# A change to a kernel

A Trainium2 kernel in Tile. Each change is traced through the code before it is run; then its result is given, and at the end why.

## The inputs

From the reference program:

~~~python
D_MODEL = 1024
BATCH = 1
SEQ = 512
DEPTH = 1
GRID_W = 64
CTX_LEN = 256
D_CONV = 1024
CONV_WIDTH = 31
N_HEADS = 8
QK_NOPE = 128
QK_ROPE = 64
V_DIM = 128
Q_LORA = 384
KV_LORA = 256
ROPE_THETA = 10000.0
Q_BLOCK = 128
ATTN_SCALE = (QK_NOPE + QK_ROPE) ** -0.5
D_FF = ((8 * D_MODEL // 3 + 255) // 256) * 256
EPS = 1e-6
_OFF_Q = 2 * D_CONV
_OFF_KV = _OFF_Q + Q_LORA
_OFF_KR = _OFF_KV + KV_LORA
_OFF_GATE = _OFF_KR + QK_ROPE
D_IN = _OFF_GATE + 2 * D_MODEL
kernel_name = "hybrid_conformer_mla_dit_block"
_first_inputs = setup_inputs
_narrow_inputs = setup_inputs
~~~

The reference program's inputs, by name, type and shape:

~~~text
x: float32 [1, 512, 1024]
c: float32 [1, 1024]
ctx: float32 [1, 256, 1024]
c_ctx: float32 [1024]
w_mod: float32 [1, 1024, 6144]
b_mod: float32 [1, 6144]
g_mix: float32 [1, 1024]
g_ffn: float32 [1, 1024]
w_in: float32 [1, 1024, 4800]
g_q: float32 [1, 384]
g_kv: float32 [1, 256]
w_uq: float32 [1, 384, 1536]
w_ukv: float32 [1, 256, 2048]
w_o_mla: float32 [1, 1024, 1024]
w_dw: float32 [1, 31, 1024]
b_dw: float32 [1, 1024]
ln_g: float32 [1, 1024]
ln_b: float32 [1, 1024]
w_pw: float32 [1, 1024, 1024]
w_out: float32 [1, 1024, 1024]
w_13: float32 [1, 1024, 5632]
w_2: float32 [1, 2816, 1024]
g_final: float32 [1024]
~~~

## The kernel

This version passes the check below.

~~~python
import itertools
from contextlib import ExitStack, contextmanager
import numpy as np
import concourse.bass as bass
import concourse.tile as tile
from concourse import mybir
from concourse._compat import with_exitstack
F32 = mybir.dt.float32
F32R = mybir.dt.float32r
AF = mybir.ActivationFunctionType
ALU = mybir.AluOpType
AX = mybir.AxisListType
ET = mybir.EngineType
PSUM = bass.MemoryType.PSUM
P = 128
D = 1024
KD = D // P
S = 512
C = 256
H = 8
TAPS = 31
PAD = TAPS // 2
FF = 2816
KF = FF // P
EPS = 1e-6
TAPS_LATER = 3000
WB = 512
GA = 4
CA = (0, 2, 3, 3, 3, 3, 3, 3)
CB = (6, 5, 5, 5, 5, 5, 5, 8)
G1 = (1, 3, 3, 3, 3, 3, 3, 3)
POOL_LO = (1, 2, 3)
G2 = (6, 5)
NB0 = 2
NB1 = 7
W_BUFS = 6
CQ = 4
CONV1 = 18
LO_P = (1, 1, 0)
WK_AT = (1, 4)
MODS = (3, 3, 3)
MCOLS = (2, 4, 7)
POOL_TAPS = (31, 0, 31, 0, 31, 0, 31, 0)
PE_KC = (2, 2, 2, 2, 2, 2, 2, 2)
WARM = (34, 9, 3)
SCALE = (128 + 64) ** -0.5
VEC = {}
_off = 0
for _n, _w in (("c", 8), ("cc", 8), ("b_mod", 48), ("g_mix", 8), ("g_ffn", 8), ("g_q", 3), ("g_kv", 2),
               ("b_dw", 8), ("ln_g", 8), ("ln_b", 8), ("g_final", 8), ("w_dw", 8 * TAPS)):
    VEC[_n] = (_off, _off + _w)
    _off += _w
NVEC = _off
@with_exitstack
def block_kernel(ctx: ExitStack, tc: tile.TileContext, I, out):
    nc = tc.nc
    pe, act, dve, pool, sp = nc.tensor, nc.scalar, nc.vector, nc.gpsimd, nc.sync
    cp = ctx.enter_context(tc.tile_pool(name="cp", bufs=1))
    wp = ctx.enter_context(tc.tile_pool(name="wp", bufs=3))
    ap = ctx.enter_context(tc.tile_pool(name="ap", bufs=60))
    tp = ctx.enter_context(tc.tile_pool(name="tp", bufs=3))
    sm = ctx.enter_context(tc.tile_pool(name="sm", bufs=4))
    bp = ctx.enter_context(tc.tile_pool(name="bp", bufs=4))
    pp = ctx.enter_context(tc.tile_pool(name="pp", bufs=1, space=PSUM))
    count = [0]
    def nm(s):
        count[0] += 1
        return f"{s}{count[0]}"
    @contextmanager
    def later(offset):
        tc.cur_priority += offset
        yield
        tc.cur_priority -= offset
    def slot(dt=F32, n=512):
        return ap.tile([P, n], dt, tag="act", name=nm("a"))
    def temp(n=512, dt=F32):
        return tp.tile([P, n], dt, tag="tmp", name=nm("t"))
    def small(n, tag="sm"):
        return sm.tile([P, n], F32, tag=f"{tag}{n}", name=nm("s"))
    def pair():
        return (bp.tile([P, 512], F32R, tag="ph", name=nm("ph"), bufs=3),
                bp.tile([P, 512], F32R, tag="pl", name=nm("pl"), bufs=3))
    def split_scaled(src, hi, lo):
        act.activation(hi, src, AF.Copy, scale=SCALE)
        dve.scalar_tensor_tensor(out=lo, in0=src, scalar=SCALE, in1=hi.bitcast(F32), op0=ALU.mult, op1=ALU.subtract)
    def split(src, hi, lo):
        act.copy(hi, src)
        dve.tensor_tensor(out=lo, in0=src, in1=hi.bitcast(F32), op=ALU.subtract)
    def load_w(src, n=1024):
        raw = wp.tile([P, n], F32, tag="wr", name=nm("wr"))
        sp.dma_start(out=raw, in_=src)
        return raw
    def w_slots(n):
        return tuple([wp.tile([P, WB], F32R, tag=t, name=nm(t), bufs=W_BUFS)[:, 0:min(WB, n - a)] for a in range(0, n, WB)]
                     for t in ("wh", "wl"))
    def wc(tiles, o, n=P):
        return tiles[o // WB][:, o % WB:o % WB + n]
    def w_hi(w, raw):
        for i, h in enumerate(w[0]):
            act.copy(h, raw[:, i * WB:i * WB + h.shape[-1]])
    def w_lo(w, raw, eng=None):
        for i, (h, l) in enumerate(zip(*w)):
            (eng or dve).tensor_tensor(out=l, in0=raw[:, i * WB:i * WB + h.shape[-1]], in1=h.bitcast(F32), op=ALU.subtract)
    def split_w(raw, n=1024, eng=None):
        w = w_slots(n)
        w_hi(w, raw)
        w_lo(w, raw, eng)
        return w
    def wtile(src, n=1024):
        return split_w(load_w(src, n), n)
    def mm3(ps, wh, wl, ah, al, first, last):
        pe.matmul(ps, lhsT=wh, rhs=ah, start=first, stop=False)
        pe.matmul(ps, lhsT=wh, rhs=al, start=False, stop=False)
        pe.matmul(ps, lhsT=wl, rhs=ah, start=False, stop=last)
    def gemm(ps, w, acts, sl=slice(None)):
        wh, wl = w
        n = len(acts)
        for k, (ah, al) in enumerate(acts):
            mm3(ps, wc(wh, k * P), wc(wl, k * P), ah[:, sl], al[:, sl], k == 0, k == n - 1)
    vec = cp.tile([P, NVEC], F32, name="vec")
    sp.dma_start(out=vec, in_=I["vec"])
    cst = cp.tile([P, 1152], F32, name="cst")
    ident, cos_t, sin_t = cst[:, 0:128], cst[:, 128:640], cst[:, 640:1152]
    stackr = cp.tile([P, 512], F32R, name="stackr")
    def v(name, i=None, n=1):
        a, b = VEC[name]
        return vec[:, a:b] if i is None else vec[:, a + i:a + i + n]
    ones = cp.tile([P, P], F32, name="ones")
    dve.memset(ones, 1.0)
    mhalf = cp.tile([P, 4], F32, name="mhalf")
    dve.memset(mhalf, -0.5)
    sc = cp.tile([P, 16], F32, name="sc")
    act.activation(sc, vec[:, 0:16], AF.Silu)
    bm1 = cp.tile([P, 16], F32, name="bm1")
    dve.tensor_scalar(out=bm1[:, 0:8], in0=v("b_mod", 8, 8), scalar1=1.0, scalar2=None, op0=ALU.add)
    dve.tensor_scalar(out=bm1[:, 8:16], in0=v("b_mod", 32, 8), scalar1=1.0, scalar2=None, op0=ALU.add)
    wdw = cp.tile([P, KD * TAPS], F32, name="wdw")
    dve.tensor_scalar(out=wdw, in0=v("w_dw"), scalar1=0.5, scalar2=None, op0=ALU.mult)
    modc = cp.tile([P, 32], F32, name="modc")
    def rstd_cols(ps, n, nb):
        var = small(nb, "var")
        dve.tensor_scalar(out=var, in0=ps, scalar1=1.0 / n, scalar2=EPS, op0=ALU.mult, op1=ALU.add)
        r = small(nb, "rst")
        pool.tensor_tensor(out=r, in0=var, in1=mhalf[:, 0:nb], op=ALU.pow)
        return r
    def spread(r, nb, psp):
        dg = temp(nb * P)
        dve.tensor_tensor(
            out=dg.rearrange("p (b j) -> p b j", b=nb),
            in0=ident.unsqueeze(1).to_broadcast([P, nb, P]),
            in1=r.unsqueeze(2).to_broadcast([P, nb, P]), op=ALU.mult)
        bc = psp(nb * P)
        pe.matmul(bc, lhsT=ones, rhs=dg, start=True, stop=True)
        return bc
    def colsum(ps, sq, nb, first, last):
        for b in range(nb):
            pe.matmul(ps[:, b:b + 1], lhsT=sq[:, b * P:(b + 1) * P], rhs=ones[:, 0:1],
                      start=first and b == 0, stop=last and b == nb - 1)
    def ps_x(n=512):
        return pp.tile([P, 512], F32, tag="x", name=nm("px"), bufs=4)[:, 0:n]
    def ps_s():
        return pp.tile([P, 1024], F32, tag="s", name=nm("ps"), bufs=2)
    hx = [(slot(F32R), slot(F32R)) for _ in range(KD)]
    def wide():
        return bp.tile([P, 768], F32, tag="p", name=nm("p"))
    def mod_steps(c, after, acc):
        acc += [slot(), slot()]
        for kc in range(8):
            for e in range(2):
                md = wide()[:, 0:512]
                dve.tensor_copy(out=md[:, 0:1], in_=after[:, 0:1])
                sp.dma_start(out=md, in_=I["w_mod25"][c, kc, :, e * 512:e * 512 + 512])
                if kc:
                    dve.scalar_tensor_tensor(out=acc[e], in0=md, scalar=sc[:, kc:kc + 1], in1=acc[e], op0=ALU.mult, op1=ALU.add)
                else:
                    dve.tensor_scalar(out=acc[e], in0=md, scalar1=sc[:, kc:kc + 1], scalar2=None, op0=ALU.mult)
                yield
    def mod_chunk(c, after):
        acc = []
        pump(mod_steps(c, after, acc), 99)
        return acc
    def mod_cols(c, acc):
        ps = ps_x(8)
        for i in range(8):
            pe.matmul(ps[:, i:i + 1], lhsT=acc[i // 4][:, (i % 4) * P:(i % 4 + 1) * P], rhs=ones[:, 0:1], start=True, stop=True)
        col = modc[:, c * 8:c * 8 + 8]
        dve.tensor_tensor(out=col, in0=ps, in1=bm1[:, 8:16] if c == 2 else v("b_mod", 16 + c * 8, 8), op=ALU.add)
        if c == 0:
            dve.tensor_scalar(out=col, in0=col, scalar1=0.5, scalar2=None, op0=ALU.mult)
        elif c == 2:
            dve.tensor_tensor(out=col, in0=col, in1=v("g_ffn", 0, 8), op=ALU.mult)
    xs, mods, wq, hcs, mcs = [], [], [], [], []
    def load_mod(k):
        t = [slot() for _ in range(4)]
        for j in range(4):
            sp.dma_start(out=t[j], in_=I["w_mod01"][k, :, 2 * j:2 * j + 2, :])
        mods.append(t)
        t = wide()
        sp.dma_start(out=t, in_=I["w_q"][k])
        wq.append(t)
    ab = (ps_s(), ps_s())
    accx = [ab[j // 2][:, (j % 2) * 512:(j % 2) * 512 + 512] for j in range(4)] + [ps_x(), ps_x()]
    tiny = ps_x
    def slab(k, kc):
        return mods[k][kc // 2][:, (kc % 2) * 256:(kc % 2) * 256 + 256]
    gm, sss = [], {}
    def gemv(k, a, b):
        if a == 0:
            gm.append(bp.tile([P, 512], F32, tag="ph", name=nm("gm"), bufs=3)[:, 0:256] if PE_KC[k] < 8 else None)
        for kc in range(a, min(b, 8 - PE_KC[k])):
            if kc == 0:
                dve.tensor_scalar(out=gm[k], in0=slab(k, kc), scalar1=sc[:, kc:kc + 1], scalar2=None, op0=ALU.mult)
            else:
                dve.scalar_tensor_tensor(out=gm[k], in0=slab(k, kc), scalar=sc[:, kc:kc + 1],
                                         in1=gm[k], op0=ALU.mult, op1=ALU.add)
    def mod_sum(k, m=None, n=0):
        ps = tiny(2)
        for j in range(2):
            ops = [(slab(k, kc), sc[:, kc:kc + 1]) for kc in range(8 - n, 8)]
            if m is not None:
                ops.append((m, ones[:, 0:1]))
            for i, (l, r) in enumerate(ops):
                pe.matmul(ps[:, j:j + 1], lhsT=l[:, j * P:(j + 1) * P], rhs=r, start=i == 0, stop=i == len(ops) - 1)
        return ps
    def warm(n):
        ps = tiny(P)
        for _ in range(n):
            pe.matmul(ps, lhsT=ones, rhs=ones, start=True, stop=True)
    def shift_scale(k, ps):
        ss = small(2, "ss")
        dve.tensor_scalar(out=ss[:, 0:1], in0=ps[:, 0:1], scalar1=v("b_mod", k), scalar2=None, op0=ALU.add)
        dve.tensor_scalar(out=ss[:, 1:2], in0=ps[:, 1:2], scalar1=bm1[:, k:k + 1], scalar2=v("g_mix", k),
                          op0=ALU.add, op1=ALU.mult)
        return ss
    def pump(it, n):
        for _ in range(n):
            if next(it, it) is it:
                break
    def ctx_steps():
        for k in range(KD):
            for kc in range(KD):
                act.activation(slab(k, kc), slab(k, kc), AF.Copy, scale=sc[:, 8 + kc:9 + kc])
                if kc == KD - 1:
                    ctx_sum(k)
                yield
    def ctx_sum(k):
        md = mods[k]
        for i, j in ((0, 1), (2, 3), (0, 2)):
            pool.tensor_tensor(out=md[i], in0=md[i], in1=md[j], op=ALU.add)
        if k % 2 == 0:
            mcs.append(slot())
        pool.tensor_tensor(out=mcs[-1][:, k % 2 * 256:k % 2 * 256 + 256], in0=md[0][:, 0:256], in1=md[0][:, 256:512], op=ALU.add)
    kva, qa, kvac, cw = [], [], [], []
    conv, o_t = [None] * KD, [None] * H
    def mm_steps(ps, w, acts):
        wh, wl = w
        n = len(acts)
        for k, (ah, al) in enumerate(acts):
            a_, b_ = wc(wh, k * P), wc(wl, k * P)
            for i, (l, r) in enumerate(((a_, ah), (a_, al), (b_, ah))):
                pe.matmul(ps, lhsT=l, rhs=r, start=k == 0 and i == 0, stop=k == n - 1 and i == 2)
                yield
    def conv_steps(i, wg=None, wa=None):
        u = bp.tile([P, S + 2 * PAD], F32, tag="u", name=nm("u"), bufs=4)
        yield u
        ps = ps_x()
        yield from mm_steps(ps, wg or wtile(I["w_in"][3 + KD + i]), hx)
        sg = temp()
        act.activation(sg, ps, AF.Tanh, scale=0.5)
        ps = ps_x()
        yield from mm_steps(ps, wa or wtile(I["w_in"][3 + i]), hx)
        pool.memset(u[:, 0:PAD], 0.0)
        pool.memset(u[:, PAD + S:], 0.0)
        dve.scalar_tensor_tensor(out=u[:, PAD:PAD + S], in0=sg, scalar=1.0, in1=ps, op0=ALU.add, op1=ALU.mult)
    def conv_taps(i, u):
        a = slot()
        conv[i] = a
        for j in range(TAPS):
            wcol = wdw[:, i * TAPS + j:i * TAPS + j + 1]
            on_pool = j >= TAPS - POOL_TAPS[i]
            if j == 0:
                (pool if on_pool else dve).tensor_scalar(
                    out=a, in0=u[:, 0:S], scalar1=wcol, scalar2=v("b_dw", i), op0=ALU.mult, op1=ALU.add)
            elif on_pool:
                t = bp.tile([P, S], F32, tag="tap", name=nm("tap"), bufs=1)
                pool.tensor_tensor(out=t, in0=u[:, j:j + S], in1=wcol.to_broadcast([P, S]), op=ALU.mult)
                pool.tensor_tensor(out=a, in0=a, in1=t, op=ALU.add)
            else:
                dve.scalar_tensor_tensor(out=a, in0=u[:, j:j + S], scalar=wcol, in1=a, op0=ALU.mult, op1=ALU.add)
    def evac(ps, n=512):
        h, l = slot(F32R), slot(F32R)
        split(ps, h, l)
        return h, l
    vt = {}
    def prep_v(wh, wl, g):
        tiles = []
        for j in range(3):
            ps = ps_x()
            for b in range(2):
                tb = 2 * j + b
                for k in range(2):
                    ah, al = kva[k] if tb < 4 else kvac[k]
                    o = (tb if tb < 4 else tb - 4) * P
                    dst = ps[:, b * 256:(b + 1) * 256]
                    rh, rl = wc(wh, k * 256, 256), wc(wl, k * 256, 256)
                    pe.matmul(dst, lhsT=ah[:, o:o + P], rhs=rh, start=k == 0, stop=False)
                    pe.matmul(dst, lhsT=ah[:, o:o + P], rhs=rl, start=False, stop=False)
                    pe.matmul(dst, lhsT=al[:, o:o + P], rhs=rh, start=False, stop=k == 1)
            tiles.append(evac(ps))
        vt[g] = tiles
    kt = {}
    def prep_kx(wh, wl, base):
        ps = ps_x()
        for k in range(2):
            o = base + k * P
            mm3(ps, wc(wh, o), wc(wl, o), kva[k][0], kva[k][1], k == 0, k == 1)
        return evac(ps)
    def prep_kc(wh, wl, base, h, kx):
        ps = ps_x(C)
        for k in range(2):
            o = base + k * P
            mm3(ps, wc(wh, o), wc(wl, o), kvac[k][0], kvac[k][1], k == 0, k == 1)
        kc = slot(F32R)
        split(ps, kc[:, 0:C], kc[:, C:2 * C])
        kt[h] = (kx, (kc[:, 0:C], kc[:, C:2 * C]))
    qn, qs = {}, {}
    def prep_qn(wh, wl, h):
        ps = ps_x()
        for k in range(3):
            mm3(ps, wc(wh, k * P), wc(wl, k * P), qa[k][0], qa[k][1], k == 0, k == 2)
        qn[h] = slot(F32R), slot(F32R)
        split_scaled(ps, *qn[h])
    def prep_qr(wh, wl):
        ps = ps_x()
        for k in range(3):
            o = 384 + k * P
            mm3(ps, wc(wh, o), wc(wl, o), qa[k][0], qa[k][1], k == 0, k == 2)
        return rope_split(rope_ts(ps))
    def rope_ts(ps):
        ts = []
        for tab in (cos_t, sin_t):
            t = temp()
            dve.tensor_tensor(out=t, in0=ps, in1=tab, op=ALU.mult)
            ts.append(t)
        return ts
    def rope_split(ts):
        o = []
        for t in ts:
            o.append(pair())
            split(t, *o[-1])
        return o
    def rope_sum(ps, terms, e):
        for i, hl in enumerate(terms):
            o = (2 * e + i) * P
            for j, x in enumerate(hl):
                pe.matmul(ps, lhsT=stackr[:, o:o + P], rhs=x, start=i + j == 0, stop=i + j == 2)
    def stack_q(h, terms):
        ps = ps_x()
        rope_sum(ps, terms, h % 2)
        t = slot(F32R)
        act.activation(t, ps, AF.Copy, scale=SCALE)
        dve.scalar_tensor_tensor(out=t[64:128, :], in0=ps[64:128, :], scalar=SCALE, in1=t[64:128, :].bitcast(F32),
                                 op0=ALU.mult, op1=ALU.subtract)
        qs[h] = t
    def prep(h):
        o = h % 2 * D
        n = 640 if o else D
        w = wtile(I["w_uq"][h // 2, :, o:o + n], n)
        if o:
            prep_qn(*w, h)
            kx = prep_kx(*w, n - 256)
            prep_kc(*w, n - 256, h, kx)
            return
        terms = prep_qr(*w)
        prep_qn(*w, h)
        kx = prep_kx(*w, n - 256)
        prep_kc(*w, n - 256, h, kx)
        stack_q(h, terms)
        prep_v(*wtile(I["w_uv"][h // 2], 512), h // 2)
        stack_q(h + 1, terms)
    def scores(h, qb):
        qh, ql = qn[h]
        (kxh, kxl), (kch, kcl) = kt[h]
        s = ps_s()
        q0 = qb * P
        for i, (l, rx_, rc_) in enumerate((
                (qh, kxh, kch), (qh, kxl, kcl), (ql, kxh, kch),
                (qs[h], krh, krc[:, 0:C]), (qs[h], krl, krc[:, C:2 * C]))):
            pe.matmul(s[:, 0:512], lhsT=l[:, q0:q0 + P], rhs=rx_, start=i == 0, stop=i == 4)
            pe.matmul(s[:, 512:768], lhsT=l[:, q0:q0 + P], rhs=rc_, start=i == 0, stop=i == 4)
        nmx = small(1, "nmx")
        dve.reduce_max(nmx, s[:, 0:768], axis=AX.X, negate=True)
        p = wide()
        den = small(1, "den")
        act.activation(p, s[:, 0:768], AF.Exp, bias=nmx, accum_out=den)
        r = small(1, "r")
        dve.reciprocal(r, den)
        act.activation(p, p, AF.Copy, scale=r)
        return p
    def attend(h, ps_):
        g, e = h // 2, h % 2
        po = ps_x()
        for kb in range(6):
            pt = ps_x()
            for qb in range(4):
                pe.transpose(pt[:, qb * P:(qb + 1) * P], ps_[qb][:, kb * P:(kb + 1) * P], ident)
            ph, pl = pair()
            split(pt, ph, pl)
            vh, vl = vt[g][kb // 2]
            o = (kb % 2) * 256 + e * P
            mm3(po, vh[:, o:o + P], vl[:, o:o + P], ph, pl, kb == 0, kb == 5)
        a = slot()
        act.copy(a, po)
        o_t[h] = a
    def gate_w(i, after=None):
        raw = wp.tile([P, D], F32, tag="wr", name=nm("wr"))
        if after is not None:
            act.copy(raw[:, 0:1], after[:, 0:1])
        sp.dma_start(out=raw, in_=I["w_in"][i])
        return split_w(raw)
    def gate(i, after=None, w=None):
        w = w or gate_w(i, after)
        ps = ps_x()
        gemm(ps, w, hx)
        t = slot()
        act.activation(t, ps, AF.Tanh, scale=0.5)
        return t
    sg_mla = [None] * KD
    def gate_mla(i, after=None, w=None):
        sg_mla[i] = gate(19 + KD + i, after, w)
    with tc.manual_schedule(engines={ET.PE, ET.DVE, ET.Activation, ET.Pool, ET.SP}):
        for k in range(KD):
            t = slot()
            sp.dma_start(out=t, in_=I["xT"][:, k, :])
            xs.append(t)
        load_mod(0)
        sp.dma_start(out=ident, in_=I["cst"][:, 0:128])
        load_mod(1)
        load_mod(2)
        load_mod(3)
        ssq = slot()
        for k in range(KD):
            sq = ssq if k == 0 else temp()
            act.activation(sq, xs[k], AF.Square)
            if k:
                dve.tensor_tensor(out=ssq, in0=ssq, in1=sq, op=ALU.add)
        warm(WARM[0])
        st = tiny(4)
        colsum(st, ssq, 4, True, True)
        warm(WARM[1])
        w = w_slots(768)
        w_hi(w, wq[0])
        gemv(0, 0, GA)
        r = rstd_cols(st, D, 4)
        w_lo(w, wq[0], pool)
        gemv(0, GA, 8)
        ps = mod_sum(0, gm[0], PE_KC[0])
        bc = spread(r, 4, tiny)
        warm(WARM[2])
        rx = slot()
        ctx_it = ctx_steps()
        for k in range(KD):
            nxt = k + 1 < KD
            if k + 4 < KD:
                load_mod(k + 4)
            if k == 1:
                cs = [slot() for _ in range(4)]
                for j in range(4):
                    sp.dma_start(out=cs[j], in_=I["ctxT"][:, j, :])
                ctxs = [cs[i // 2][:, (i % 2) * C:(i % 2) * C + C] for i in range(KD)]
            if k == 3:
                sp.dma_start(out=cst[:, 128:1152], in_=I["cst"][:, 128:1152])
                mats = slot()
                sp.dma_start(out=mats, in_=I["cst"][:, 1152:1664])
            if k == 4:
                load_c = [load_w(I["w_in"][3 + o]) for o in (KD, 0, KD + 1, 1)]
            pump(ctx_it, CA[k])
            if nxt:
                gemv(k + 1, 0, G1[k])
            ss = shift_scale(k, ps)
            if nxt:
                gemv(k + 1, G1[k], 3)
            hh, hl = hx[k]
            t = temp()
            dve.scalar_tensor_tensor(out=t, in0=xs[k], scalar=ss[:, 1:2], in1=rx if k else bc, op0=ALU.mult, op1=ALU.mult)
            act.activation(hh, t, AF.Identity, bias=ss[:, 0:1])
            if k == 0:
                act.copy(rx, bc)
            if nxt:
                w2 = w_slots(768)
                w_hi(w2, wq[k + 1])
                gemv(k + 1, 3, G2[k > 0])
            dve.scalar_tensor_tensor(out=hl, in0=t, scalar=ss[:, 0:1], in1=hh.bitcast(F32), op0=ALU.add, op1=ALU.subtract)
            if nxt:
                gemv(k + 1, G2[k > 0], 8)
            if nxt:
                w_lo(w2, wq[k + 1], pool if k + 1 in POOL_LO else dve)
            if k >= KD - 2:
                cw.append(split_w(load_c[k - KD + 2]))
            pump(ctx_it, CB[k])
            for j in range(6):
                pe.matmul(accx[j], lhsT=wc(w[0], j * P), rhs=hh, start=k == 0, stop=False)
            if nxt:
                ps = mod_sum(k + 1, gm[k + 1], PE_KC[k + 1])
            for j in range(6):
                pe.matmul(accx[j], lhsT=wc(w[1], j * P), rhs=hh, start=False, stop=False)
            for j in range(6):
                pe.matmul(accx[j], lhsT=wc(w[0], j * P), rhs=hl, start=False, stop=k == KD - 1)
            if nxt:
                w = w2
        def squares(srcs, n):
            o = []
            for p_ in srcs:
                sq = slot(n=n)
                act.activation(sq, p_, AF.Square)
                o.append(sq)
            return o
        def added(o):
            for sq in o[1:]:
                dve.tensor_tensor(out=o[0], in0=o[0], in1=sq, op=ALU.add)
            return o[0]
        def diag(r, n):
            dg = slot(n=n)
            dve.tensor_tensor(
                out=dg.rearrange("p (b j) -> p b j", b=n // P),
                in0=ident.unsqueeze(1).to_broadcast([P, n // P, P]),
                in1=r.unsqueeze(2).to_broadcast([P, n // P, P]), op=ALU.mult)
            return dg
        def bcast(dg, n):
            bc = tiny(n)
            pe.matmul(bc, lhsT=ones, rhs=dg, start=True, stop=True)
            o = slot(n=n)
            act.copy(o, bc)
            return o
        def latent_t(srcs, g, bc, dst, n):
            ts = []
            for i, s_ in enumerate(srcs):
                t = slot(n=n)
                dve.scalar_tensor_tensor(out=t, in0=s_, scalar=v(g, i), in1=bc, op0=ALU.mult, op1=ALU.mult)
                act.copy(dst[i][0], t)
                ts.append(t)
            return ts
        def latent_lo(ts, dst):
            for i, t in enumerate(ts):
                dve.tensor_tensor(out=dst[i][1], in0=t, in1=dst[i][0].bitcast(F32), op=ALU.subtract)
        for n_, lst in ((2, kva), (3, qa)):
            for _ in range(n_):
                lst.append((slot(F32R), slot(F32R)))
        krh, krl = slot(F32R), slot(F32R)
        krc = slot(F32R)
        for _ in range(2):
            h_ = slot(F32R)
            kvac.append((h_[:, 0:C], h_[:, C:2 * C]))
        def ctx_mods(a, b):
            for k in range(a, b):
                m = mcs[k // 2][:, k % 2 * 256:k % 2 * 256 + 256]
                for j in range(2):
                    pe.matmul(pm[:, j * 8 + k:j * 8 + k + 1], lhsT=m[:, j * P:(j + 1) * P], rhs=ones[:, 0:1], start=True, stop=True)
        misc = tiny()
        st_kv, st_q, st_c, st_c2, pm = misc[:, 0:4], misc[:, 4:8], misc[:, 8:10], misc[:, 10:12], misc[:, 16:32]
        steps = conv_steps(0, cw[0], cw[1])
        u0 = next(steps)
        pump(steps, 5)
        kq = squares(accx[2:4], S)
        qq = squares([accx[5], accx[0], accx[1]], S)
        q2 = slot()
        act.copy(q2, accx[5])
        colsum(st_kv, added(kq), 4, True, True)
        r_kv = rstd_cols(st_kv, 256, 4)
        qs_ = added(qq)
        tk = rope_ts(accx[4])
        dg_kv = diag(r_kv, S)
        tk = rope_split(tk)
        act.copy(stackr, mats)
        cw += [w_slots(D)]
        w_hi(cw[2], load_c[2])
        cq = squares(ctxs[:CQ], C)
        pump(steps, 6)
        colsum(st_q, qs_, 4, True, True)
        r_q = rstd_cols(st_q, 384, 4)
        pump(steps, 6)
        bc_kv = bcast(dg_kv, S)
        cq += squares(ctxs[CQ:], C)
        for sq in cq[1:]:
            pool.tensor_tensor(out=cq[0], in0=cq[0], in1=sq, op=ALU.add)
        dg_q = diag(r_q, S)
        rope_sum(accx[4], tk, 0)
        act.copy(krh, accx[4])
        dve.tensor_tensor(out=krl, in0=accx[4], in1=krh.bitcast(F32), op=ALU.subtract)
        pump(steps, 5)
        w_lo(cw[2], load_c[2])
        latent_lo(latent_t(accx[2:4], "g_kv", bc_kv, kva, S), kva)
        bc_q = bcast(dg_q, S)
        for k in range(0, KD, 2):
            ctx_mods(k, k + 2)
            pump(steps, 3)
        load_w8 = [load_w(I["w_in"][1]), load_w(I["w_in"][2]), load_w(I["w_uq"][0, :, 0:D]), load_w(I["w_in"][0]),
                   load_w(I["w_uv"][0], 512)]
        tq = latent_t([accx[0], accx[1], q2], "g_q", bc_q, qa, S)
        pump(steps, 2)
        colsum(st_c, cq[0], 2, True, True)
        r_c = rstd_cols(st_c, D, 2)
        ssc = small(16, "ssc")
        dve.tensor_tensor(out=ssc[:, 0:8], in0=pm[:, 0:8], in1=v("b_mod", 0, 8), op=ALU.add)
        dve.tensor_tensor(out=ssc[:, 8:16], in0=pm[:, 8:16], in1=bm1[:, 0:8], op=ALU.add)
        dve.tensor_tensor(out=ssc[:, 8:16], in0=ssc[:, 8:16], in1=v("g_mix", 0, 8), op=ALU.mult)
        dg_c = diag(r_c, C)
        latent_lo(tq, qa)
        cw += [split_w(load_c[3], D, pool if LO_P[0] else dve)]
        pump(steps, 10)
        rc = bcast(dg_c, C)
        pump(steps, 99)
        steps = conv_steps(1, cw[2], cw[3])
        u1 = next(steps)
        pump(steps, 24)
        ts, wk = [], []
        for k in range(KD + 1):
            if k < KD:
                t = temp(C)
                dve.scalar_tensor_tensor(out=t, in0=ctxs[k], scalar=ssc[:, 8 + k:9 + k], in1=rc, op0=ALU.mult, op1=ALU.mult)
                hc = slot(F32R)
                hcs.append((hc[:, 0:C], hc[:, C:2 * C]))
                act.activation(hcs[k][0], t, AF.Identity, bias=ssc[:, k:k + 1])
                ts.append(t)
            if k:
                dve.scalar_tensor_tensor(out=hcs[k - 1][1], in0=ts[k - 1], scalar=ssc[:, k - 1:k], in1=hcs[k - 1][0].bitcast(F32),
                                         op0=ALU.add, op1=ALU.subtract)
            if k in WK_AT:
                wk.append(split_w(load_w8[len(wk)], D, pool if LO_P[1 + len(wk)] else dve))
        pump(steps, CONV1)
        pkv = ps_x()
        for j in range(2):
            gemm(pkv[:, j * C:(j + 1) * C], wk[j], hcs)
        wu = split_w(load_w8[2])
        kq = squares([pkv[:, 0:C], pkv[:, C:2 * C]], C)
        pump(steps, 5)
        colsum(st_c2, added(kq), 2, True, True)
        r_c2 = rstd_cols(st_c2, 256, 2)
        wkr = split_w(load_w8[3])
        dg_c = diag(r_c2, C)
        pump(steps, 99)
        terms = prep_qr(*wu)
        prep_qn(*wu, 0)
        bc_c = bcast(dg_c, C)
        pkr = ps_x(C)
        gemm(pkr, wkr, hcs)
        latent_lo(latent_t([pkv[:, 0:C], pkv[:, C:2 * C]], "g_kv", bc_c, kvac, C), kvac)
        wv = split_w(load_w8[4], 512)
        split(pkr, krc[:, 0:C], krc[:, C:2 * C])
        stack_q(0, terms)
        kx = prep_kx(*wu, 768)
        stack_q(1, terms)
        prep_kc(*wu, 768, 0, kx)
        prep_v(*wv, 0)
    with later(TAPS_LATER):
        conv_taps(0, u0)
        conv_taps(1, u1)
    for h in range(H):
        pr = [scores(h, qb) for qb in range(2)]
        if h < 6:
            it = conv_steps(h + 2)
            u = next(it)
            pump(it, 24)
        pr += [scores(h, qb) for qb in range(2, 4)]
        if h < 6:
            pump(it, 99)
            with later(TAPS_LATER):
                conv_taps(h + 2, u)
        if h + 1 < H:
            prep(h + 1)
        if h == 6:
            gate_mla(0, o_t[4])
        if h == 7:
            gate_mla(1, o_t[5])
            gate_mla(2, o_t[5])
        attend(h, pr)
    for i in range(3, KD):
        gate_mla(i, o_t[6])
    if True:
        maccs = [[], [], []]
        mods_it = itertools.chain(*(mod_steps(i, o_t[7], maccs[i]) for i in range(3)))
        tot = slot()
        for i in range(1, KD):
            dve.tensor_tensor(out=tot, in0=conv[0] if i == 1 else tot, in1=conv[i], op=ALU.add)
        sg_conv = [gate(19 + i, o_t[6]) for i in range(2)]
        mean = ps_x()
        pe.matmul(mean, lhsT=ones, rhs=tot, start=True, stop=True)
        ssq = slot()
        for i in range(KD):
            dve.scalar_tensor_tensor(out=conv[i], in0=mean, scalar=-1.0 / D, in1=conv[i], op0=ALU.mult, op1=ALU.add)
            sq = temp() if i else ssq
            act.activation(sq, conv[i], AF.Square)
            if i:
                dve.tensor_tensor(out=ssq, in0=ssq, in1=sq, op=ALU.add)
        for i in range(2, 7):
            sg_conv.append(gate(19 + i, o_t[6]))
            pump(mods_it, MODS[0])
        st = ps_x(4)
        colsum(st, ssq, 4, True, True)
        sg_conv.append(gate(19 + 7, o_t[6]))
        oa = []
        for h in range(H):
            a, b = slot(F32R), slot(F32R)
            split(o_t[h], a, b)
            oa.append((a, b))
        bc = spread(rstd_cols(st, D, 4), 4, ps_x)
        yc = []
        for i in range(KD):
            dve.tensor_tensor(out=conv[i], in0=conv[i], in1=bc, op=ALU.mult)
            t = temp()
            act.activation(t, conv[i], AF.Silu, bias=v("ln_b", i), scale=v("ln_g", i))
            a, b = slot(F32R), slot(F32R)
            split(t, a, b)
            yc.append((a, b))
        m1 = []
        for i in range(KD):
            w = wtile(I["w_o"][i])
            ps = ps_x()
            gemm(ps, w, oa)
            dve.scalar_tensor_tensor(out=sg_mla[i], in0=sg_mla[i], scalar=1.0, in1=ps, op0=ALU.add, op1=ALU.mult)
            m1.append(sg_mla[i])
            pump(mods_it, MODS[1])
        mg = []
        for i in range(KD):
            w = wtile(I["w_pw"][i])
            ps = ps_x()
            gemm(ps, w, yc)
            t = sg_conv[i]
            dve.scalar_tensor_tensor(out=t, in0=t, scalar=1.0, in1=ps, op0=ALU.add, op1=ALU.mult)
            dve.tensor_tensor(out=t, in0=t, in1=m1[i], op=ALU.add)
            a, b = slot(F32R), slot(F32R)
            split(t, a, b)
            mg.append((a, b))
            pump(mods_it, MODS[2])
            if i in MCOLS:
                mod_cols(MCOLS.index(i), maccs[MCOLS.index(i)])
        HALF = (slice(0, 256), slice(256, 512))
        x2 = []
        sq2 = slot()
        ssqs = [sq2[:, 0:256], sq2[:, 256:512]]
        def out_tile(i, ps, sl, hf):
            dve.scalar_tensor_tensor(out=x2[i][:, sl], in0=ps, scalar=modc[:, i:i + 1], in1=x2[i][:, sl], op0=ALU.mult, op1=ALU.add)
            for q in hf:
                sq = temp(256)
                act.activation(sq, x2[i][:, HALF[q]], AF.Square)
                if i == 0:
                    dve.tensor_copy(out=ssqs[q], in_=sq)
                else:
                    dve.tensor_tensor(out=ssqs[q], in0=ssqs[q], in1=sq, op=ALU.add)
        for i in range(KD):
            t = slot() if i < 5 else bp.tile([P, S + 2 * PAD], F32, tag="u", name=nm("x2"), bufs=4)[:, 0:S]
            act.copy(t[:, 0:1], m1[0][:, 0:1])
            sp.dma_start(out=t, in_=I["xT"][:, i, :])
            x2.append(t)
        for i in range(5):
            ps = ps_x()
            gemm(ps, wtile(I["w_out"][i]), mg)
            out_tile(i, ps, slice(0, 512), (0, 1))
        wo = {i: wtile(I["w_out"][i]) for i in (5, 6, 7)}
        hx2 = [(slot(F32R), slot(F32R)) for _ in range(KD)]
        gt = []
        def glu(pa, pb):
            a = temp()
            act.activation(a, pa, AF.Silu)
            t = temp()
            dve.tensor_tensor(out=t, in0=pb, in1=a, op=ALU.mult)
            h, l = pair() if len(gt) >= KF - 3 else (slot(F32R), slot(F32R))
            split(t, h, l)
            gt.append((h, l))
        def half(i, q, hooks={}):
            ps = ps_x(256)
            wh, wl = wo[i]
            for k in range(KD):
                if k in hooks:
                    hooks[k]()
                mm3(ps, wc(wh, k * P), wc(wl, k * P), mg[k][0][:, HALF[q]], mg[k][1][:, HALF[q]], k == 0, k == KD - 1)
            return ps
        def half_out(i, q, ps):
            sl = HALF[q]
            dve.scalar_tensor_tensor(out=x2[i][:, sl], in0=ps, scalar=modc[:, i:i + 1], in1=x2[i][:, sl], op0=ALU.mult, op1=ALU.add)
            sq = temp(256)
            act.activation(sq, x2[i][:, sl], AF.Square)
            if i < 7:
                dve.tensor_tensor(out=ssqs[q], in0=ssqs[q], in1=sq, op=ALU.add)
            return sq
        st, bcs, dgs, sq7 = [None, None], [None, None], [None, None], [None, None]
        def n_part(q):
            st[q] = ps_x(2)
            colsum(st[q], ssqs[q], 2, True, False)
        def n_sum(q):
            colsum(st[q], sq7[q], 2, False, True)
        def n_diag(q, r):
            dgs[q] = temp(256)
            dve.tensor_tensor(
                out=dgs[q].rearrange("p (b j) -> p b j", b=2),
                in0=ident.unsqueeze(1).to_broadcast([P, 2, P]),
                in1=r.unsqueeze(2).to_broadcast([P, 2, P]), op=ALU.mult)
        def n_bcast(q):
            bcs[q] = ps_x(256)
            pe.matmul(bcs[q], lhsT=ones, rhs=dgs[q], start=True, stop=True)
        pend = []
        def n_lo():
            if pend:
                q, k, t = pend.pop()
                hh, hl = hx2[k]
                dve.scalar_tensor_tensor(out=hl[:, HALF[q]], in0=t, scalar=modc[:, 8 + k:9 + k], in1=hh[:, HALF[q]].bitcast(F32),
                                         op0=ALU.add, op1=ALU.subtract)
        def n_hx(q, *ks):
            sl = HALF[q]
            for k in ks:
                t = temp(256)
                dve.scalar_tensor_tensor(out=t, in0=x2[k][:, sl], scalar=modc[:, 16 + k:17 + k], in1=bcs[q], op0=ALU.mult, op1=ALU.mult)
                act.activation(hx2[k][0][:, sl], t, AF.Identity, bias=modc[:, 8 + k:9 + k])
                n_lo()
                pend.append((q, k, t))
        def mm_half(ps, w, k, q):
            mm3(ps[:, HALF[q]], wc(w[0], k * P), wc(w[1], k * P), hx2[k][0][:, HALF[q]], hx2[k][1][:, HALF[q]], k == 0, k == KD - 1)
        raw = [load_w(I["w_13"][j]) for j in (0, KF, 1)]
        w13 = [w_slots(D) for _ in range(3)]
        with tc.manual_schedule(engines={ET.PE, ET.DVE, ET.Activation, ET.Pool}):
            half_out(5, 0, half(5, 0))
            half_out(6, 0, half(6, 0))
            ps = half(7, 0, {6: lambda: n_part(0)})
            sq7[0] = half_out(7, 0, ps)
            ps = half(5, 1, {4: lambda: n_sum(0)})
            r = rstd_cols(st[0], D, 2)
            n_diag(0, r)
            half_out(5, 1, ps)
            w_hi(w13[0], raw[0])
            w_lo(w13[0], raw[0], pool)
            ps = half(6, 1, {NB0: lambda: n_bcast(0)})
            n_hx(0, 0, 1)
            half_out(6, 1, ps)
            w_hi(w13[1], raw[1])
            w_lo(w13[1], raw[1], pool)
            n_hx(0, 2, 3)
            ps = half(7, 1, {6: lambda: n_part(1)})
            sq7[1] = half_out(7, 1, ps)
            n_hx(0, 4, 5)
            pa = ps_s()
            pb = ps_s()
            for k in range(KD):
                if k == 4:
                    n_sum(1)
                    r = rstd_cols(st[1], D, 2)
                    w_hi(w13[2], raw[2])
                    w_lo(w13[2], raw[2], pool)
                    n_hx(0, 6, 7)
                    n_diag(1, r)
                    n_lo()
                if k == NB1:
                    n_bcast(1)
                for j in range(2):
                    mm_half(pa[:, j * 512:j * 512 + 512], w13[j], k, 0)
            n_hx(1, *range(KD))
            n_lo()
            for k in range(KD):
                mm_half(pb, w13[2], k, 0)
            for k in range(KD):
                for j in range(2):
                    mm_half(pa[:, j * 512:j * 512 + 512], w13[j], k, 1)
            for k in range(KD):
                mm_half(pb, w13[2], k, 1)
        glu(pa[:, 0:512], pa[:, 512:1024])
        gemm(pb[:, 512:1024], wtile(I["w_13"][KF + 1]), hx2)
        glu(pb[:, 0:512], pb[:, 512:1024])
        for j in range(2, KF):
            ps = ps_s()
            pab = [ps[:, 0:512], ps[:, 512:1024]]
            for e, o in enumerate((j, KF + j)):
                w = wtile(I["w_13"][o])
                gemm(pab[e], w, hx2)
            glu(*pab)
            if j == 4:
                macc = mod_chunk(3, x2[0])
            if j == 14:
                mod_cols(3, macc)
        sq2 = slot()
        ssqs = [sq2[:, 0:256], sq2[:, 256:512]]
        PARTS = ((0, 8), (8, 16), (16, 22))
        def ff_tile(i, ps, sl, hf):
            dve.scalar_tensor_tensor(out=x2[i][:, sl], in0=ps, scalar=modc[:, 24 + i:25 + i], in1=x2[i][:, sl], op0=ALU.mult, op1=ALU.add)
            for q in hf:
                sq = temp(256)
                act.activation(sq, x2[i][:, HALF[q]], AF.Square)
                if i == 0:
                    dve.tensor_copy(out=ssqs[q], in_=sq)
                else:
                    dve.tensor_tensor(out=ssqs[q], in0=ssqs[q], in1=sq, op=ALU.add)
        def w_2(i):
            return [wtile(I["w_2"][i, :, a * P:b * P], (b - a) * P) for a, b in PARTS]
        def w2_gemm(ps, ws, sl, hooks={}):
            for (a, b), (wh, wl) in zip(PARTS, ws):
                for k in range(a, b):
                    if k in hooks:
                        hooks[k]()
                    o = (k - a) * P
                    mm3(ps, wc(wh, o), wc(wl, o), gt[k][0][:, sl], gt[k][1][:, sl], k == 0, k == KF - 1)
        for i in range(KD - 1):
            ps = ps_x()
            w2_gemm(ps, w_2(i), slice(0, 512))
            ff_tile(i, ps, slice(0, 512), (0, 1))
        ws = w_2(KD - 1)
        i = KD - 1
        st, dg, xg = [None, None], [None, None], [slot() for _ in range(KD)]
        def f_part(q):
            st[q] = ps_x(2)
            colsum(st[q], ssqs[q], 2, True, False)
        def f_sum(q, sq):
            colsum(st[q], sq, 2, False, True)
            r = rstd_cols(st[q], D, 2)
            dg[q] = temp(256)
            dve.tensor_tensor(
                out=dg[q].rearrange("p (b j) -> p b j", b=2),
                in0=ident.unsqueeze(1).to_broadcast([P, 2, P]),
                in1=r.unsqueeze(2).to_broadcast([P, 2, P]), op=ALU.mult)
        def f_out(q):
            sl = HALF[q]
            bc = ps_x(256)
            pe.matmul(bc, lhsT=ones, rhs=dg[q], start=True, stop=True)
            for k in range(0, KD, 2):
                t = slot()
                for e in range(2):
                    dve.tensor_tensor(out=t[:, HALF[e]], in0=xg[k + e][:, sl], in1=bc, op=ALU.mult)
                if k < KD - 2:
                    sp.dma_start(out=out[k:k + 2, :, sl].rearrange("k p s -> p k s"), in_=t.rearrange("p (k s) -> p k s", k=2))
                else:
                    for e in range(2):
                        sp.dma_start(out=out[k + e, :, sl], in_=t[:, HALF[e]])
        def f_tile(ps, q):
            sl = HALF[q]
            dve.scalar_tensor_tensor(out=x2[i][:, sl], in0=ps, scalar=modc[:, 24 + i:25 + i], in1=x2[i][:, sl], op0=ALU.mult, op1=ALU.add)
            sq = temp(256)
            act.activation(sq, x2[i][:, sl], AF.Square)
            act.activation(xg[i][:, sl], x2[i][:, sl], AF.Copy, scale=v("g_final", i))
            return sq
        with tc.manual_schedule(engines={ET.PE, ET.DVE, ET.Activation, ET.Pool}):
            ps = ps_x(256)
            w2_gemm(ps, ws, HALF[0])
            sq = f_tile(ps, 0)
            for k in range(KD - 1):
                act.activation(xg[k], x2[k], AF.Copy, scale=v("g_final", k))
            ps = ps_x(256)
            w2_gemm(ps, ws, HALF[1], {1: lambda: f_part(0), 4: lambda: f_sum(0, sq), 11: lambda: f_out(0), 18: lambda: f_part(1)})
            f_sum(1, f_tile(ps, 1))
            f_out(1)
def _rope_consts():
    f32 = np.float32
    t = np.arange(S)
    inv = (f32(10000.0) ** (-np.arange(0, 32, 2, dtype=f32) / f32(32))).astype(f32)
    tab = np.zeros((P, 1664), f32)
    for r in range(P):
        pos = (t // 64 if r % 64 < 32 else t % 64).astype(f32)
        ang = (pos * inv[r % 16]).astype(f32)
        tab[r, 128:640] = np.cos(ang)
        tab[r, 640:1152] = np.sin(ang) if r % 32 < 16 else -np.sin(ang)
    tab[:, 0:128] = np.eye(P, dtype=f32)
    i = np.arange(P)
    for e in range(2):
        src = 64 * e + i % 64
        for j, row in enumerate((src, src ^ 16)):
            tab[row, 1152 + (2 * e + j) * P + i] = 1.0
    return tab
def _cols(a):
    a = np.asarray(a).reshape(-1, P)
    return a.T
def _tiles(w):
    k, n = w.shape
    return np.ascontiguousarray(w.reshape(k // P, P, n // P, P).transpose(2, 1, 0, 3)).reshape(n // P, P, k)
def _layout(i):
    i = {n: np.asarray(a) for n, a in i.items()}
    w_in = i["w_in"][0]
    a, g, q, kv, kr, gc, gm = np.split(w_in, [1024, 2048, 2432, 2688, 2752, 3776], axis=1)
    w_q = np.concatenate([q[:, :256], kv, kr, kr, q[:, 256:]], axis=1)
    uq = i["w_uq"][0].reshape(3, P, 4, 2, 192)
    ukv = i["w_ukv"][0].reshape(2, P, H, 2, P)
    qn = uq[..., :P].transpose(3, 2, 1, 0, 4).reshape(2, 4, P, 384)
    qr = uq[..., P:].transpose(2, 1, 0, 3, 4).reshape(4, P, 384)
    uk = ukv[:, :, :, 0].transpose(2, 1, 0, 3).reshape(4, 2, P, 256)
    mod = i["w_mod"][0].reshape(KD, P, 6, KD, P)
    o = {
        "xT": i["x"][0].T.reshape(KD, P, S).transpose(1, 0, 2),
        "ctxT": i["ctx"][0].T.reshape(4, 2, P, C).transpose(2, 0, 1, 3).reshape(P, 4, 2 * C),
        "cst": _rope_consts(),
        "vec": np.concatenate([
            _cols(i["c"]), _cols(i["c_ctx"]), _cols(i["b_mod"]), _cols(i["g_mix"]), _cols(i["g_ffn"]),
            _cols(i["g_q"]), _cols(i["g_kv"]), _cols(i["b_dw"]), _cols(i["ln_g"]), _cols(i["ln_b"]),
            _cols(i["g_final"]),
            i["w_dw"][0].reshape(TAPS, KD, P).transpose(2, 1, 0).reshape(P, KD * TAPS)], axis=1),
        "w_mod01": mod[:, :, 0:2].transpose(3, 1, 0, 2, 4).reshape(KD, P, KD, 256),
        "w_mod25": mod[:, :, 2:6].transpose(2, 0, 1, 3, 4).reshape(4, KD, P, D),
        "w_q": w_q.reshape(KD, P, 768),
        "w_in": _tiles(np.concatenate([kr, kr, kv, a, g, gc, gm], axis=1)),
        "w_uq": np.concatenate([qn[0], qr, uk[:, 0], qn[1], uk[:, 1]], axis=2),
        "w_uv": ukv[:, :, :, 1].reshape(2, P, 4, 256).transpose(2, 1, 0, 3).reshape(4, P, 512),
        "w_o": _tiles(i["w_o_mla"][0]),
        "w_pw": _tiles(i["w_pw"][0]),
        "w_out": _tiles(i["w_out"][0]),
        "w_13": _tiles(i["w_13"][0]),
        "w_2": _tiles(i["w_2"][0]),
    }
    return {n: np.ascontiguousarray(x) for n, x in o.items()}
SHAPES = {
    "xT": (P, KD, S), "ctxT": (P, 4, 2 * C), "cst": (P, 1664), "vec": (P, NVEC),
    "w_mod01": (KD, P, KD, 256), "w_mod25": (4, KD, P, D), "w_q": (KD, P, 768), "w_in": (35, P, D),
    "w_uq": (4, P, 1664), "w_uv": (4, P, 512), "w_o": (KD, P, D), "w_pw": (KD, P, D), "w_out": (KD, P, D),
    "w_13": (2 * KF, P, D), "w_2": (KD, P, FF),
}
def program():
    import concourse.bacc as bacc
    nc = bacc.Bacc("TRN2", target_bir_lowering=False, num_devices=1)
    ins = {n: nc.dram_tensor(f"in_{n}_dram", s, F32, kind="ExternalInput").ap() for n, s in SHAPES.items()}
    out = nc.dram_tensor("out_0_dram", (KD, P, S), F32, kind="ExternalOutput").ap()
    with tile.TileContext(nc) as tc:
        block_kernel(tc, ins, out)
    return nc
def kernel(**inputs):
    from concourse.bass_utils import run_bass_kernel_spmd
    arrays = {f"in_{n}_dram": a for n, a in _layout(inputs).items()}
    r = run_bass_kernel_spmd(program(), [arrays], core_ids=[0])
    got = r.results[0]["out_0_dram"]
    return np.ascontiguousarray(got.reshape(D, S).T).reshape(1, S, D)
~~~

## The check

Each version is built for the chip and then run in the instruction-level simulator with its race detector on. The run must end, and the outputs must be finite and agree with the reference within bounds. A version can fail by a data race, a semaphore race, a deadlock, NaN or inf, wrong values, a read of memory that it has not written, or a refusal by the build. The simulator fills memory that was never written with NaN and refuses most reads of bytes that still belong to an earlier tile. Tile gives a tile its slot at its first write; tiles of one tag take their slots in the order in which the code first writes them, while other ready work may be reordered; a deadlock over slots is found when the kernel is built.

## Change 1, to the kernel above

~~~diff
--- before.py
+++ after.py
@@ -40,7 +40,7 @@
 WK_AT = (1, 4)
 MODS = (3, 3, 3)
 MCOLS = (2, 4, 7)
-POOL_TAPS = (31, 0, 31, 0, 31, 0, 31, 0)
+DVE_TILES = (1, 4, 7)
 PE_KC = (2, 2, 2, 2, 2, 2, 2, 2)
 WARM = (34, 9, 3)
 SCALE = (128 + 64) ** -0.5
@@ -57,7 +57,7 @@
     pe, act, dve, pool, sp = nc.tensor, nc.scalar, nc.vector, nc.gpsimd, nc.sync
     cp = ctx.enter_context(tc.tile_pool(name="cp", bufs=1))
     wp = ctx.enter_context(tc.tile_pool(name="wp", bufs=3))
-    ap = ctx.enter_context(tc.tile_pool(name="ap", bufs=60))
+    ap = ctx.enter_context(tc.tile_pool(name="ap", bufs=62))
     tp = ctx.enter_context(tc.tile_pool(name="tp", bufs=3))
     sm = ctx.enter_context(tc.tile_pool(name="sm", bufs=4))
     bp = ctx.enter_context(tc.tile_pool(name="bp", bufs=4))
@@ -157,7 +157,9 @@
             pe.matmul(ps[:, b:b + 1], lhsT=sq[:, b * P:(b + 1) * P], rhs=ones[:, 0:1],
                       start=first and b == 0, stop=last and b == nb - 1)
     def ps_x(n=512):
-        return pp.tile([P, 512], F32, tag="x", name=nm("px"), bufs=4)[:, 0:n]
+        return pp.tile([P, 512], F32, tag="x", name=nm("px"), bufs=3)[:, 0:n]
+    def ps_c():
+        return pp.tile([P, 512], F32, tag="c", name=nm("pc"))
     def ps_s():
         return pp.tile([P, 1024], F32, tag="s", name=nm("ps"), bufs=2)
     hx = [(slot(F32R), slot(F32R)) for _ in range(KD)]
@@ -199,7 +201,7 @@
         sp.dma_start(out=t, in_=I["w_q"][k])
         wq.append(t)
     ab = (ps_s(), ps_s())
-    accx = [ab[j // 2][:, (j % 2) * 512:(j % 2) * 512 + 512] for j in range(4)] + [ps_x(), ps_x()]
+    accx = [ab[j // 2][:, (j % 2) * 512:(j % 2) * 512 + 512] for j in range(4)] + [ps_x(), ps_c()]
     tiny = ps_x
     def slab(k, kc):
         return mods[k][kc // 2][:, (kc % 2) * 256:(kc % 2) * 256 + 256]
@@ -275,18 +277,21 @@
     def conv_taps(i, u):
         a = slot()
         conv[i] = a
+        acc = ps_c() if i in DVE_TILES else a
         for j in range(TAPS):
             wcol = wdw[:, i * TAPS + j:i * TAPS + j + 1]
-            on_pool = j >= TAPS - POOL_TAPS[i]
-            if j == 0:
-                (pool if on_pool else dve).tensor_scalar(
-                    out=a, in0=u[:, 0:S], scalar1=wcol, scalar2=v("b_dw", i), op0=ALU.mult, op1=ALU.add)
-            elif on_pool:
-                t = bp.tile([P, S], F32, tag="tap", name=nm("tap"), bufs=1)
-                pool.tensor_tensor(out=t, in0=u[:, j:j + S], in1=wcol.to_broadcast([P, S]), op=ALU.mult)
+            src = u[:, j:j + S]
+            if i in DVE_TILES:
+                if j == 0:
+                    dve.tensor_scalar(out=acc, in0=src, scalar1=wcol, scalar2=v("b_dw", i), op0=ALU.mult, op1=ALU.add)
+                else:
+                    dve.scalar_tensor_tensor(out=a if j == TAPS - 1 else acc, in0=src, scalar=wcol, in1=acc, op0=ALU.mult, op1=ALU.add)
+            elif j == 0:
+                act.activation(a, src, AF.Identity, scale=wcol, bias=v("b_dw", i))
+            else:
+                t = bp.tile([P, S], F32, tag="tap", name=nm("tap"), bufs=3)
+                act.activation(t, src, AF.Copy, scale=wcol)
                 pool.tensor_tensor(out=a, in0=a, in1=t, op=ALU.add)
-            else:
-                dve.scalar_tensor_tensor(out=a, in0=u[:, j:j + S], scalar=wcol, in1=a, op0=ALU.mult, op1=ALU.add)
     def evac(ps, n=512):
         h, l = slot(F32R), slot(F32R)
         split(ps, h, l)
@@ -527,7 +532,7 @@
                 in1=r.unsqueeze(2).to_broadcast([P, n // P, P]), op=ALU.mult)
             return dg
         def bcast(dg, n):
-            bc = tiny(n)
+            bc = ps_c()[:, 0:n]
             pe.matmul(bc, lhsT=ones, rhs=dg, start=True, stop=True)
             o = slot(n=n)
             act.copy(o, bc)
@@ -1008,7 +1013,7 @@
 }
 def program():
     import concourse.bacc as bacc
-    nc = bacc.Bacc("TRN2", target_bir_lowering=False, num_devices=1)
+    nc = bacc.Bacc("TRN2", target_bir_lowering=False, num_devices=1, dynamic_dma_scratch_size=2048)
     ins = {n: nc.dram_tensor(f"in_{n}_dram", s, F32, kind="ExternalInput").ap() for n, s in SHAPES.items()}
     out = nc.dram_tensor("out_0_dram", (KD, P, S), F32, kind="ExternalOutput").ap()
     with tile.TileContext(nc) as tc:
~~~

### Trace

1. Hunks in order.
 - `POOL_TAPS` becomes `DVE_TILES = (1, 4, 7)`.
 - Pool `ap` goes from 60 to 62 slots of 2048 bytes.
 - PSUM tag `x` drops from 4 to 3 buffers, and a new `ps_c` takes tag `c` with the pool's `bufs=1`.
 - `accx[5]` moves from tag `x` to `c`.
 - `conv_taps` is rewritten. Tiles 1, 4 and 7 run on DVE with a PSUM accumulator. The others scale on ACT and add on Pool, and tag `tap` goes from 1 to 3.
 - `bcast` takes its PSUM from `ps_c`.
 - `Bacc` gets `dynamic_dma_scratch_size=2048`.

2. Names. `POOL_TAPS` was read only in `conv_taps`, and that read is gone. `DVE_TILES` is a module constant, and `ps_c` is defined before `accx`.

3. PSUM space. `s` has 2 tiles of 4096 bytes, which is 4 banks; `x` has 3 and `c` has 1. The total is 8 banks of 8.

4. SBUF in bytes per partition, with rows rounded to 32.
 - `cp`: vec 365 columns 1472, cst 4608, stackr 2048, ones 512, mhalf 32, sc 64, bm1 64, wdw 992, modc 128. Sum 9920.
 - `wp`: 3×4096 + 6×2048 + 6×2048 = 36864.
 - `ap`: 62×2048 = 126976. `tp`: 6144.
 - `sm`: eight tags of 4×32 plus ssc16 at 4×64 = 1280.
 - `bp`: ph 6144, pl 6144, p 12288, u 4×2176 = 8704, tap 6144. Sum 39424.
 - The total is 220608. The former version is 8192 less, 212416, under about 208 KiB.
 The Trainium skill's SBUF page gives 224 KiB active with 16 KiB of it set aside for the SWDGE descriptor ring. With 2048 in place of 16384, the room is about 227,200 and about 6,600 remain. Every DMA here is `sp.dma_start`, which is HWDGE and uses no SBUF ring. Whether the builder takes 2048 as a value is not printed.

5. Does `bcast` overwrite `accx[5]` while it is needed? Its last writes are the k=7 matmuls. Its reads are `squares([accx[5], accx[0], accx[1]], S)` and `act.copy(q2, accx[5])`, both before `bc_kv = bcast(dg_kv, S)`. Later `latent_t([accx[0], accx[1], q2], ...)` reads the copy. For its slot, the PE matmul of bc_kv waits on ACT work listed earlier. Each `bcast` ends in `act.copy(o, bc)`, so bc_kv, bc_q, rc and bc_c follow each other in one slot with nothing held. Closed by that copy.

6. Do three `x` slots suffice in the first manual region, where each engine keeps the written order?
 - Start: warm0, st, warm1 take three. mod_sum takes warm0's. The spread tile takes st's or warm1's, and warm2 the remaining one. `accx[4]` then needs one while ps and bc are at most live, and warm2 is done.
 - k=0: `shift_scale`, the product with `bc` and `act.copy(rx, bc)` precede the matmuls, so later trips hold accx[4] and one ps.
 - After the loop: conv ps, misc at `colsum(st_kv...)`, and accx[4] make exactly 3. The next new `x` tile is the conv's second ps, after 24 matmul steps. Pumps before the `rope_sum(accx[4], tk, 0)` total 5+6+6 = 17, so accx[4] is evacuated by `krh`/`krl` first, and the tanh frees the first ps.
 - Middle: misc, conv 1's second ps (18 steps in) and `pkv` are 3 again. `st_c2` lies in misc. Before `prep_qr`, `pump(steps, 99)` finishes the conv and `r_c2` was the last read of misc.
 - End: pkv, the qn ps and pkr are 3, with the qr ps freed by `rope_ts`. stack_q comes after the latents and `split(pkr...)` have read theirs.
 No wait points forward in the written order.

7. The later manual regions. In the half region, at `n_part(1)` inside half(7, 1) the live ones are ps71, bcs[0] and the new st[1]; ps61 is freed by `half_out(6, 1, ps)`, earlier on DVE and dependent only on finished PE work. At `k == NB1` bcs[1] needs a slot: bcs[0] was last read by `n_hx(0, 6, 7)` at k=4, and ps71 by half_out. In the last region, `f_part(1)` at k=18 finds ps and bc live, with st[0] read by `rstd_cols` at k=4. Three hold.

8. Free-scheduled parts. attend holds po and one pt. The conv ps stays alone across scores. mean plus a gate ps is 2, and st, gate ps and spread's bc are 3. mod_cols adds one to a gemm ps. None reaches 4.

9. Tag `c` in `conv_taps`. Its order is bc_c, acc of 1, acc of 4, acc of 7. Each acc is last read at j=30, in code before the next acc. Tile 1 cannot wait on tile 4, so one slot suffices.

10. The suspicious part: for tiles 1, 4, 7, `a = slot()` is first written only at j=30, under `later(TAPS_LATER)`. Can this close a cycle over tag `act`? No other act tile is first written between j=0 and j=30 in code, so a's place in the order is unchanged. The chain before it needs u, acc and constants, all from earlier code. Later act tiles may be delayed by 31 DVE operations, but the written order stays feasible, with two more slots than before. Cost in time only.

11. DVE by hand, i=1. j=0: acc = u[0:512]·w + b_dw. j=15: acc = u[15:527]·w + acc. j=30: a = u[30:542]·w + acc, where u is 542 wide. `in0` is SBUF and `in1` is the only PSUM tensor, within the skill's PSUM rule of one such input. The fp32 output is legal. No matmul accumulates in that bank afterwards, so written-bits do not matter. `conv[1]` is a, fully written at j=30.

12. ACT/Pool path, i=0. j=0: Identity with scale wcol and bias b_dw, both [P,1]. It writes all of a. j=1: ACT writes t, Pool adds it. j=30: the same with u[30:542]. The ScalarE page gives `func(scale * in + bias)` with pointer operands, and Copy with a column scale is used as in `ctx_steps`. Pool touches only SBUF. Three tap slots rotate, freed by each Pool add. Consecutive Pool adds use the same partitions per core, so the skill's cross-core hazard does not arise. Tile orders ACT's first write of a before Pool's add.

13. u's edges come from `pool.memset` on both PADs and its middle from DVE. ACT now reads them on another engine, with a tracked dependency. The factor 0.5 is still in wdw. Sum order is unchanged.

14. Weighing. No certain fault was found. The riskiest new access is bc_kv in the single `c` slot that accx[5] held, closed by `act.copy(q2, accx[5])`; next is the late first write of a, closed by step 10. The residual doubt is the scratch argument and the slot scheduling. The forecast is that it passes.

Verdict before the run: it passes the check (chance of passing: 86 in 100).

### Result

The version passed the check.

## Why change 1 passed

A near version deadlocked:

~~~text
DeadlockException: Deadlock detected!
Tile a895_3712 (needed by I-3714, InstTensorTensor from kernel.py::88) is waiting for a slot of tag 'act' of pool 'ap' (bufs=59); all of that tag's slots are held by a10_101, a11_102, a12_103, a13_104, a14_105, a15_106, a16_107, a171_809, a172_810, a173_811, a174_812, a175_813, a176_814, a177_815, a178_816, a179_817, a180_818, a181_819, a182_820, a183_821, a184_822, a185_823, a1_92, a2_93, a322_1402, a353_1494, a388_1678, a3_94, a451_1888, a486_2042, a4_95, a542_2287, a577_2441, a5_96, a640_2651, a675_2805, a6_97, a702_2931, a703_2932, a705_2948, a706_2949, a708_2965, a709_2966, a731_3050, a76 [cut]
[cut]
~~~

From that version to this one (the hunks that bear on the fault; 4 others are left out):

~~~diff
--- before.py
+++ after.py
@@ -58,5 +58,5 @@
     cp = ctx.enter_context(tc.tile_pool(name="cp", bufs=1))
     wp = ctx.enter_context(tc.tile_pool(name="wp", bufs=3))
-    ap = ctx.enter_context(tc.tile_pool(name="ap", bufs=59))
+    ap = ctx.enter_context(tc.tile_pool(name="ap", bufs=62))
     tp = ctx.enter_context(tc.tile_pool(name="tp", bufs=3))
     sm = ctx.enter_context(tc.tile_pool(name="sm", bufs=4))
@@ -276,16 +278,19 @@
         a = slot()
         conv[i] = a
+        acc = ps_c() if i in DVE_TILES else a
         for j in range(TAPS):
             wcol = wdw[:, i * TAPS + j:i * TAPS + j + 1]
-            on_pool = j >= TAPS - POOL_TAPS[i]
-            if j == 0:
-                (pool if on_pool else dve).tensor_scalar(
-                    out=a, in0=u[:, 0:S], scalar1=wcol, scalar2=v("b_dw", i), op0=ALU.mult, op1=ALU.add)
-            elif on_pool:
-                t = bp.tile([P, S], F32, tag="tap", name=nm("tap"), bufs=1)
-                pool.tensor_tensor(out=t, in0=u[:, j:j + S], in1=wcol.to_broadcast([P, S]), op=ALU.mult)
+            src = u[:, j:j + S]
+            if i in DVE_TILES:
+                if j == 0:
+                    dve.tensor_scalar(out=acc, in0=src, scalar1=wcol, scalar2=v("b_dw", i), op0=ALU.mult, op1=ALU.add)
+                else:
+                    dve.scalar_tensor_tensor(out=a if j == TAPS - 1 else acc, in0=src, scalar=wcol, in1=acc, op0=ALU.mult, op1=ALU.add)
+            elif j == 0:
+                act.activation(a, src, AF.Identity, scale=wcol, bias=v("b_dw", i))
+            else:
+                t = bp.tile([P, S], F32, tag="tap", name=nm("tap"), bufs=3)
+                act.activation(t, src, AF.Copy, scale=wcol)
                 pool.tensor_tensor(out=a, in0=a, in1=t, op=ALU.add)
-            else:
-                dve.scalar_tensor_tensor(out=a, in0=u[:, j:j + S], scalar=wcol, in1=a, op0=ALU.mult, op1=ALU.add)
     def evac(ps, n=512):
         h, l = slot(F32R), slot(F32R)
@@ -1009,5 +1014,5 @@
 def program():
     import concourse.bacc as bacc
-    nc = bacc.Bacc("TRN2", target_bir_lowering=False, num_devices=1)
+    nc = bacc.Bacc("TRN2", target_bir_lowering=False, num_devices=1, dynamic_dma_scratch_size=2048)
     ins = {n: nc.dram_tensor(f"in_{n}_dram", s, F32, kind="ExternalInput").ap() for n, s in SHAPES.items()}
     out = nc.dram_tensor("out_0_dram", (KD, P, S), F32, kind="ExternalOutput").ap()
~~~

The easiest place to break was the number of `act` slots. Long-lived tiles keep them: `hx` holds 16 from the first stage until the last `gate`, and 15 more are written for `kva`, `qa`, `krh`, `krl`, `krc` and `kvac`. The conv outputs and `o_t` are added on top.

In the printed hunks the near version differs from the starting kernel only in `bufs=59` against `bufs=60`; its other lines there are the starting kernel's. The four hunks left out are not shown. The starting kernel passes with 60. With 59 the build stops: `a895_3712` waits for tag `act` of pool `ap`. The printed holders include a1 to a6, a10 to a16 and all 15 of a171 to a185, likely the `hx` and latent tiles above. The waiting instruction is likely the low-half subtract of `split`.

The line that prevents this is `bufs=62`, three slots more. `a = slot()` keeps its place in the order of first writes. The rewrite adds no `act` tile, because DVE tiles accumulate in `ps_c()`. The room comes from `dynamic_dma_scratch_size=2048`: 220608 bytes would exceed the roughly 208 KiB left under a 16 KiB scratch.

The deciding rule comes from the message: a tile whose tag has no slot that can still be released is a deadlock at build. Whether 59, 60 or 61 would suffice with the new taps is not run.

On a chip. No chip run of this version is shown, and a pass in the simulator leaves that open.

The trace in hindsight. Step 10 decided the real risk: it asks about a cycle over tag `act`, keeps the place of `a` in the order, and notes 62 slots against 60. Its "the written order stays feasible" rests on the starting kernel's pass, since the live `act` tiles were never counted; if the hunks left out hold the starting kernel's lines too, its margin was nil, as 59 deadlocks. Step 14 ranked the single `c` slot first, while the near run points at `act`. Step 4 recounts to 220608, with about 6,600 left of about 227,200, and the result settles that the build takes 2048. It also settles in the build that three `x` slots and one `c` slot suffice, which steps 5 to 9 argued, step 8 with few counts.

To carry over. When a change moves the first write of a long-lived tile or alters a pool's `bufs`, count the tiles of that tag alive at the peak and compare with the slots, since one slot fewer can turn a passing kernel into a build deadlock. If slots are added, also sum the SBUF bytes against the limit and the scratch.
